# A change to a kernel

A Trainium2 kernel in raw Bass. Each change is traced through the code before it is run; then its result is given, and at the end why.

## The inputs

From the reference program:

~~~python
D_MODEL = 1024
BATCH = 1
SEQ = 512
DEPTH = 2
GRID_W = 64
CTX_LEN = 256
N_MIXERS = 2
GLA_HEADS = 4
GLA_DK = D_MODEL // 2
GLA_DV = D_MODEL
GLA_HEAD_K = GLA_DK // GLA_HEADS
GLA_HEAD_V = GLA_DV // GLA_HEADS
GLA_GATE_RANK = 16
GLA_TAU = 16.0
GLA_CHUNK = 64
LRU_WIDTH = D_MODEL
LRU_BLOCKS = 4
LRU_BLOCK = LRU_WIDTH // LRU_BLOCKS
LRU_C = 8.0
CONV_W = 4
CONV_LEFT = 2
FFN_HIDDEN = -(-8 * D_MODEL // (3 * 256)) * 256
EPS = 1e-6
kernel_name = "hybrid_gla_rglru_prefix_dit"
_drawn_inputs = setup_inputs
def setup_inputs(seed: int = 0) -> dict:
    key = jax.random.key(seed)
    ks = list(jax.random.split(key, 32))
    n_gla = (DEPTH + 1) // 2
    n_lru = DEPTH // 2
    D = D_MODEL
    nrm = lambda k, shape, s: jax.random.normal(k, shape, jnp.float32) * s
    u_a = jax.random.uniform(ks[21], (n_lru, 2, LRU_WIDTH), jnp.float32, 0.9, 0.999)
    s_root = u_a ** (1.0 / LRU_C)
    return {
        'x': nrm(ks[0], (BATCH, SEQ, D), 1.0),
        'c': nrm(ks[1], (BATCH, D), 1.0),
        'ctx': nrm(ks[2], (BATCH, CTX_LEN, D), 1.0),
        'c_ctx': nrm(ks[3], (D,), 1.0),
        'norm_mix_g': 1.0 + nrm(ks[4], (DEPTH, D), 0.1),
        'norm_ffn_g': 1.0 + nrm(ks[5], (DEPTH, D), 0.1),
        'w_mod': nrm(ks[6], (DEPTH, D, 6 * D), D ** -0.5),
        'b_mod': nrm(ks[7], (DEPTH, 6 * D), 0.02),
        'gla_w_in': nrm(ks[8], (n_gla, D, 2 * GLA_DK + 2 * GLA_DV), D ** -0.5),
        'gla_gate_w1': nrm(ks[9], (n_gla, 2, D, GLA_GATE_RANK), D ** -0.5),
        'gla_gate_w2': nrm(ks[10], (n_gla, 2, GLA_GATE_RANK, GLA_DK), GLA_GATE_RANK ** -0.5),
        'gla_gate_b': nrm(ks[11], (n_gla, 2, GLA_DK), 0.5),
        'gla_head_norm_g': 1.0 + nrm(ks[12], (n_gla, GLA_HEAD_V), 0.1),
        'gla_w_out': nrm(ks[13], (n_gla, GLA_DV, D), GLA_DV ** -0.5),
        'lru_w_in': nrm(ks[14], (n_lru, D, 2 * LRU_WIDTH), D ** -0.5),
        'lru_conv_w': nrm(ks[15], (n_lru, CONV_W, LRU_WIDTH), CONV_W ** -0.5),
        'lru_conv_b': nrm(ks[16], (n_lru, LRU_WIDTH), 0.02),
        'lru_gate_a_w': nrm(ks[17], (n_lru, 2, LRU_BLOCKS, LRU_BLOCK, LRU_BLOCK), LRU_BLOCK ** -0.5),
        'lru_gate_a_b': nrm(ks[18], (n_lru, 2, LRU_WIDTH), 0.1),
        'lru_gate_x_w': nrm(ks[19], (n_lru, 2, LRU_BLOCKS, LRU_BLOCK, LRU_BLOCK), LRU_BLOCK ** -0.5),
        'lru_gate_x_b': nrm(ks[20], (n_lru, 2, LRU_WIDTH), 0.1),
        'lru_lambda': jnp.log(s_root) - jnp.log1p(-s_root),
        'lru_w_out': nrm(ks[22], (n_lru, LRU_WIDTH, D), LRU_WIDTH ** -0.5),
        'ffn_w1': nrm(ks[23], (DEPTH, D, FFN_HIDDEN), D ** -0.5),
        'ffn_w3': nrm(ks[24], (DEPTH, D, FFN_HIDDEN), D ** -0.5),
        'ffn_w2': nrm(ks[25], (DEPTH, FFN_HIDDEN, D), FFN_HIDDEN ** -0.5),
        'final_norm_g': 1.0 + nrm(ks[26], (D,), 0.1),
    }
def setup_inputs(seed=0):
    import zlib
    import numpy as np
    out = dict(_drawn_inputs(seed))
    spreads = {}
    factors = {'lru_gate_a_b': 4.921}
    for name, (base, spread) in spreads.items():
        noise = np.random.default_rng([zlib.crc32(name.encode()), seed]).standard_normal(out[name].shape)
        drawn = base * np.exp(spread * noise) if base else spread * noise
        out[name] = __import__('jax').numpy.asarray(drawn.astype(out[name].dtype))
    for name, factor in factors.items():
        out[name] = (out[name] * factor).astype(out[name].dtype)
    return out
~~~

## The kernel

This version passes the check below. Parts that the changes do not touch are left out, as marked.

~~~python
from contextlib import ExitStack, contextmanager
import concourse.bass as bass
from concourse import mybir
P = 128
F32 = mybir.dt.float32
F32R = mybir.dt.float32r
BF16 = mybir.dt.bfloat16
I32 = mybir.dt.int32
ALU = mybir.AluOpType
ACT = mybir.ActivationFunctionType
LAT, CTX = 512, 256
TOK = LAT + CTX
D = 1024
KT = D // P
HEADS = 4
CHUNK = 64
# ... lines 17 to 29 left out
BOTH = [(0, 0, LAT), (1, LAT, CTX)]
ONLY_LAT = [(0, 0, LAT)]
Q_TURN = 0
Q_STAT = [[4, 58], [0, 0]]
# ... lines 34 to 39 left out
Q_STAT[0][1] = Q_OUT0 + 4
Q_FFN0 = Q_STAT[0][1] + 1
FFN_DUOS = sum(n + 4 for _, n in FFN_PARTS)
Q_STAT[1][0] = Q_FFN0 + FFN_DUOS
# ... lines 44 to 46 left out
Q_STAT[1][1] = Q_OUT1 + 4
# ... lines 48 to 59 left out
SEC_FIRST = [1, 0]
SEC_HEAD = 2
V_BMOD, V_NMIX, V_NFFN = 0, 96, 112
V_C, V_GB, V_HN, V_CW, V_CB, V_BA, V_BX, V_LAM, V_END = 0, 16, 24, 26, 58, 66, 82, 98, 114
class Steps:
    def __init__(self, eng, sem):
        self.eng, self.sem, self.base, self.k, self.i, self.per = eng, sem, 0, 0, 0, 0
    def mark(self, ins):
        ins.then_inc(self.sem, 1)
        self.k += 1
    def wait(self):
        self.eng.wait_ge(self.sem, self.base + self.i * self.per + self.k)
# ... lines 72 to 82 left out
def build(nc, x, c, ctx_in, c_ctx, norm_mix_g, norm_ffn_g, w_mod, b_mod, gla_w_in, gla_gate_w1, gla_gate_w2,
# ... lines 84 to 86 left out
    with es:
# ... lines 88 to 93 left out
        def place(name, shape, dt, offset):
            return nc.alloc_sbuf_tensor_at(name, shape, dt, offset=offset)
        KB = 1024
        X_AT, A_AT, H_AT = region(24 * KB), region(48 * KB), region(48 * KB)
        W_AT, M_AT, T_AT = region(48 * KB), region(8 * KB), region(24 * KB)
# ... lines 99 to 103 left out
        xres = place("xres", [P, KT, TOK], F32, X_AT)
        a_hi = place("a_hi", [P, KT, TOK], F32R, A_AT)
        a_lo = place("a_lo", [P, KT, TOK], F32R, A_AT + 24 * KB)
        h_hi = place("h_hi", [P, 8, TOK], F32R, H_AT)
        h_lo = place("h_lo", [P, 8, TOK], F32R, H_AT + 24 * KB)
        raw = [place(f"raw{b}", [P, 8, 256], F32, W_AT + 8 * KB * b) for b in range(2)]
# ... lines 110 to 115 stand in the diff
        sq = [place(f"sq{b}", [P, 2, TOK], F32, T_AT + 6 * KB * b) for b in range(2)]
        sqsum = place("sqsum", [P, TOK], F32, T_AT + 12 * KB)
        rinv = place("rinv", [P, TOK], F32, T_AT + 15 * KB)
        normed = [place(f"normed{b}", [P, TOK], F32, T_AT + 18 * KB + 3 * KB * b) for b in range(2)]
        o_all = place("o_all", [P, 8, TOK], F32, H_AT)
        t_low = place("t_low", [64, TOK], F32, H_AT + 18 * KB)
        gate2 = place("gate2", [64, 2, P], F32, H_AT + 22 * KB)
# ... lines 123 to 154 left out
        ident = small("ident", [P, P])
# ... lines 156 to 159 left out
        cs = small("cs", [P, KT, 2])
# ... lines 161 to 164 left out
        lw = small("lw", [P, 4, 16])
# ... lines 166 to 169 left out
        vec_psum = es.enter_context(nc.psum_tensor("vec_psum", [P, 512], F32))
        mod_psum = es.enter_context(nc.psum_tensor("mod_psum", [P, 512], F32))
        def sem(name):
            return es.enter_context(nc.semaphore(name))
        consts_made, pads_made = sem("consts_made"), sem("pads_made")
        vec_loaded, x_loaded = sem("vec_loaded"), sem("x_loaded")
        first_loaded = [sem(f"first_loaded{b}") for b in range(2)]
        vec_turned, vec_ready, cs_ready = sem("vec_turned"), sem("vec_ready"), sem("cs_ready")
# ... lines 178 to 184 stand in the diff
        act_step, dve_step = sem("act_step"), sem("dve_step")
        squared, summed, scaled, hi_split, a_ready = (sem("squared"), sem("summed"), sem("scaled"),
                                                      sem("hi_split"), sem("a_ready"))
        z_logged, cum_ready, exps_ready = sem("z_logged"), sem("cum_ready"), sem("exps_ready")
        o_squared, o_summed, rinv_ready, gated = (sem("o_squared"), sem("o_summed"), sem("rinv_ready"),
                                                  sem("gated"))
        hid_ready = sem("hid_ready")
        conv_done, u_ready, sig_done, tanh_done, a_sq, factor, root, scanned, lruc_ready = (
            sem("conv_done"), sem("u_ready"), sem("sig_done"), sem("tanh_done"), sem("a_sq"), sem("factor"),
            sem("root"), sem("scanned"), sem("lruc_ready"))
        u_rounded = sem("u_rounded")
        y_rooted, final_g_loaded, stored = sem("y_rooted"), sem("final_g_loaded"), sem("stored")
        l_exp, l_w = sem("l_exp"), sem("l_w")
# ... lines 198 to 203 left out
        def half(i):
            if isinstance(i, tuple):
                base, per, reg = i
# ... lines 207 to 209 left out
        def whole(i):
            return i[0] + i[1] * i[2] if isinstance(i, tuple) else i
        def plus(i, k):
            return (i[0] + k, i[1], i[2]) if isinstance(i, tuple) else i + k
        def par(i):
            return (i[0] if isinstance(i, tuple) else i) % 2
        def wait_done(eng, q):
            eng.wait_ge(duo_done, whole(q) + 1)
        def wait_moved(eng, q):
# ... lines 219 to 224 stand in the diff
        def _(sp):
            def raw_free(ch):
                if isinstance(ch, tuple) or ch >= 2:
                    sp.wait_ge(lo_ready, whole(ch) - 1)
            def load(ch, first, second):
                raw_free(ch)
                for dst, src in (first, second):
                    sp.dma_start(dst, src).then_inc(raw_loaded[par(ch)], 16)
# ... lines 233 to 237 left out
            def mod_pieces(u, layer, col, pieces=range(8)):
                v = w_mod[layer].rearrange("(k p) n -> p k n", p=P)
                for p in pieces:
                    sp.wait_ge(mod_used, whole(u) + p + 1)
                    sp.dma_start(mod_ring[p % 2][:], v[:, :, bass.ds(col + p * P, P)]).then_inc(mod_loaded[p % 2], 16)
            def mod_section(s, pieces=range(8)):
                mod_pieces(8 * (s - SEC_HEAD), s // 6, (s % 6) * D, pieces)
            def rows(dst, src):
                sp.dma_start(dst, src).then_inc(vec_loaded, 16)
# ... lines 247 to 259 left out
            sp.dma_start(x_rows[:, 0:4], x[0].rearrange("(t p) n -> p t n", p=P)).then_inc(x_loaded, 16)
            sp.dma_start(x_rows[:, 4:6], ctx_in[0].rearrange("(t p) n -> p t n", p=P)).then_inc(x_loaded, 16)
            sp.wait_ge(pads_made, 1)
# ... lines 263 to 270 stand in the diff
                load(ch, (r[:, :, 0:P], qk[:, :, 0, bass.ds(h * P, P)]), (r[:, :, P:2 * P], qk[:, :, 1, bass.ds(h * P, P)]))
                columns(plus(ch, 1), gla_w_in[0], 2 * LAT + 256 * h)
            def gate2_load(h):
                for d in range(2):
                    sp.dma_start(gate2[32 * d:32 * d + RANK, d], gla_gate_w2[0, d, :, bass.ds(h * P, P)]
                                 ).then_inc(gate2_loaded, 16)
            head_loads(C_HEAD, 0)
            sp.wait_ge(gate2_zeroed, 1)
            gate2_load(0)
            with sp.Fori(0, HEADS - 1) as h:
                head_loads((C_HEAD + 2, 2, h), h + 1)
                sp.wait_ge(duo_done, Q_HEAD + 1 + PER_HEAD * h)
# ... lines 283 to 319 left out
            for n in range(4):
# ... lines 321 to 328 left out
                for d in range(2):
                    for m, w in enumerate((ga, gx)):
                        sp.dma_start(r[:, 4 * d + 2 * m:4 * d + 2 * m + 2], w[d, n]
                                     ).then_inc((raw_loaded[par(ch + 2)], gates_loaded)[m], 16)
# ... lines 333 to 338 left out
            sp.wait_ge(mod_used, 2 + 8 * 10)
            sp.dma_start(final_g[:], final_norm_g.partition_broadcast(P)).then_inc(final_g_loaded, 16)
            y_dram = out[0].rearrange("(t p) n -> t p n", p=P)
            for t in range(4):
                wait_moved(sp, Q_FINAL + t)
                sp.dma_start(y_dram[t], y_rows[t][:]).then_inc(stored, 16)
            sp.wait_ge(stored, 64)
        @block.gpsimd
        def _(pool):
# ... lines 348 to 365 left out
            def low(ch, cols=256):
                b = par(ch)
                pool.wait_ge(hi_ready, whole(ch) + 1)
# ... lines 369 to 375 left out
        def _(pe):
            def duo_wait(q):
                if isinstance(q, tuple) or q >= 2:
                    pe.wait_ge(duo_moved[par(q)], half(q))
            def chunk_wait(ch):
                pe.wait_ge(hi_ready, whole(ch) + 1)
                pe.wait_ge(lo_ready, whole(ch) + 1)
            def tile_out(ps, t, part, n):
                return ps[:, t, 0:n] if part == 0 else ps[:, 2, t * CTX:t * CTX + n]
            def tile_pair(ch, q, parts, act_hi, act_lo, rows=8, ready=None, pieces=None, cols=(0, 1), k0=0,
# ... lines 386 to 388 left out
                ps, hi, lo = duo(par(q)), w_hi[par(ch)], w_lo[par(ch)]
                by_row = by_row and ready is not None
                order = [(t, k) for k in range(rows) for t in cols] if by_row else [(t, k) for t in cols for k in range(rows)]
                for n_, (t, k) in enumerate(order):
# ... lines 393 to 398 left out
                    for part, s, n in parts:
                        begin = first and not (by_row and part == 1 and t != cols[0])
                        pe.matmul(tile_out(ps, t, part, n), wh, act_hi[:, k, s:s + n], start=begin, stop=False,
                                  skip_group_check=True)
                    for part, s, n in parts:
                        pe.matmul(tile_out(ps, t, part, n), wh, act_lo[:, k, s:s + n], start=False, stop=False,
                                  skip_group_check=True)
                    for part, s, n in parts:
                        mm = pe.matmul(tile_out(ps, t, part, n), wl, act_hi[:, k, s:s + n], start=False, stop=last,
                                       skip_group_check=True)
                return mm
# ... lines 410 to 431 stand in the diff
                for part, s, w in parts:
                    mm = pe.matmul(tile_out(duo(q), 0, part, w), ones[:], src[:, s:s + w], start=True, stop=True)
                mm.then_inc(duo_done, 1)
            pe.wait_ge(consts_made, 1)
            pe.wait_ge(vec_loaded, 16 * 12)
            pe.transpose(vec_psum[:, 0:P], vec_rows[:, 0], ident[:])
            pe.transpose(vec_psum[:, P:P + V_END], vec_rows[0:V_END, 1], ident[0:V_END, 0:V_END]).then_inc(vec_turned, 1)
            pe.wait_ge(x_loaded, 32)
            for i in range(4):
                q = Q_TURN + i
                duo_wait(q)
                for t in range(2):
                    f = 2 * i + t
                    for tau in range(TT):
                        dst = (duo(q)[:, t, tau * P:(tau + 1) * P] if tau < 4
                               else duo(q)[:, 2, t * CTX + (tau - 4) * P:t * CTX + (tau - 3) * P])
                        mm = pe.transpose(dst, x_rows[:, tau, f * P:(f + 1) * P], ident[:])
# ... lines 449 to 463 stand in the diff
                q0 = (Q_HEAD, PER_HEAD, h)
                pe.wait_ge(gate2_loaded, 32 * h + 32)
                duo_wait(q0)
                for d in range(2):
                    for part, s, n in BOTH:
                        mm = pe.matmul(tile_out(duo(par(q0)), d, part, n), gate2[:, d], t_low[:, s:s + n], start=True, stop=True,
                                       skip_group_check=True)
                mm.then_inc(duo_done, 1)
                ch = (C_HEAD, 2, h)
                tile_pair(ch, plus(q0, 1), BOTH, a_hi, a_lo).then_inc(duo_done, 1)
# ... lines 474 to 477 left out
                for tau in range(TT):
                    dst = duo(par(qv))[:, tau // 2, (tau % 2) * 256:(tau % 2) * 256 + 256]
                    for k in range(KT):
# ... lines 481 to 483 left out
                        mm = pe.matmul(dst, al, hi[:, k], start=False, stop=k == KT - 1, skip_group_check=True)
                mm.then_inc(duo_done, 1)
                sec = (SEC_HEAD, 1, h)
                mod_piece(sec, 0)
                wait_moved(pe, plus(q0, 1))
                qt = plus(q0, 3)
                duo_wait(qt)
                for j in range(12):
                    d, tau = j // 6, j % 6
                    mm = pe.transpose(duo(par(qt))[:, j // 4, (j % 4) * P:(j % 4 + 1) * P],
                                      k_end[:, d, tau * P:(tau + 1) * P], ident[:])
                mm.then_inc(duo_done, 1)
                mod_piece(sec, 1)
                qa = plus(q0, 4)
                duo_wait(qa)
                for j in range(12):
                    d, tau = j // 6, j % 6
                    mm = pe.matmul(duo(par(qa))[:, j // 4, (j % 4) * P:(j % 4 + 1) * P],
                                   k_inv[:, d, tau * P:(tau + 1) * P], q_dec[:, d, tau * P:(tau + 1) * P],
# ... lines 503 to 508 stand in the diff
                    qu = plus(q0, 5 + g)
                    duo_wait(qu)
                    for s, n in enumerate(chunks):
                        r = CHUNK * (n % 2)
                        mm = pe.matmul(state_psum(qu, s),
# ... lines 514 to 520 stand in the diff
                wait_moved(pe, qa)
                qo = plus(q0, 9)
                duo_wait(qo)
                for tau in range(TT):
                    for v in range(2):
                        c0 = (tau % 2) * 256 + v * P
                        dst = duo(par(qo))[:, tau // 2, c0:c0 + P]
                        pe.matmul(dst, v_tok[:, tau, v * P:(v + 1) * P], att[:, tau], start=True, stop=False,
                                  skip_group_check=True)
                        mm = pe.matmul(dst, v_tok[:, tau, v * P:(v + 1) * P], att[:, 6 + tau], start=False,
                                       stop=False, skip_group_check=True)
                        for n in (2 * tau, 2 * tau + 1):
                            for d in range(2):
                                s = STATE_BEFORE[d][n]
                                if s is not None:
                                    mm = pe.matmul(duo(par(qo))[:, tau // 2, c0 + CHUNK * (n % 2):c0 + CHUNK * (n % 2) + CHUNK],
                                                   states[:, s, v * P:(v + 1) * P],
# ... lines 538 to 553 stand in the diff
                                  ready=a_wait(("out", layer)) if b == 0 else None).then_inc(duo_done, 1)
            def ffn(layer, parts):
# ... lines 556 to 562 stand in the diff
                        tile_pair((ch, 2, i), (q, 2, i), parts, a_hi, a_lo,
                                  ready=a_wait(("prep", layer, 1)) if part == 0 else None).then_inc(duo_done, 1)
# ... lines 565 to 572 left out
            def mod_pair(s, half_):
                for p in range(4 * half_, 4 * half_ + 4):
                    mod_piece(s, p)
            project_out(0, BOTH)
# ... lines 577 to 583 stand in the diff
                    tile_pair(ch, q0, BOTH, a_hi, a_lo, ready=a_wait(("prep", 1, 0)) if b == 0 else None
                              ).then_inc(duo_done, 1)
                    tile_pair(plus(ch, 1), plus(q0, 1), ONLY_LAT, a_hi, a_lo,
                              pieces=lambda p: mod_piece(9, (2 * b + p, 4, i))).then_inc(duo_done, 1)
                    pe.wait_ge(u_ready, 2 * i + b + 1)
# ... lines 589 to 594 stand in the diff
            wait_moved(pe, Q_FINAL - 1)
            for t in range(4):
                q = Q_FINAL + t
                duo_wait(q)
                for f in range(KT):
                    mm = pe.transpose(duo(q)[:, f // 4, (f % 4) * P:(f % 4 + 1) * P], xres[:, f, t * P:(t + 1) * P],
                                      ident[:])
                mm.then_inc(duo_done, 1)
        @block.scalar
        def _(act):
            steps = Steps(act, act_step)
            def high(ch, q_before, cols=256):
# ... lines 607 to 612 left out
                act.activation(w_hi[b][:, :, 0:cols], raw[b][:, :, 0:cols], ACT.Copy).then_inc(hi_ready, 1)
            def part_psum(q, part):
                ps = duo(par(q))
                return ps[:, 0:2, :] if part == 0 else ps[:, 2, :].rearrange("p (t n) -> p t n", t=2)
            def tile_psum(q, t, part):
                ps = duo(par(q))
                return ps[:, t, :] if part == 0 else ps[:, 2, t * CTX:(t + 1) * CTX]
            def square(pair, n, width):
                if not isinstance(pair, tuple) and pair >= 2 or isinstance(pair, tuple) and pair[0] >= 2:
                    act.wait_ge(summed, whole(pair) - 1)
                act.activation(sq[par(pair)][:, :, 0:width], xres[:, bass.ds(2 * whole(n), 2), 0:width], ACT.Square
                               ).then_inc(squared, 1)
            def prep(layer, which, parts):
                n = 2 * layer + which
                q = Q_STAT[layer][which]
                wait_done(act, q)
                for part, s, w in parts:
                    ins = act.activation(rinv[:, s:s + w], tile_psum(q, 0, part), ACT.Sqrt, bias=eps[:, 0:1],
                                         scale=1.0 / D)
                    if part == parts[-1][0]:
                        moved(ins, q)
                sec = 6 * layer + 3 * which
                if n == 0:
                    act.wait_ge(mod_ready, 2)
                for m in range(KT):
                    act.wait_ge(scaled, 8 * n + m + 1)
                    for part, s, w in parts:
                        dst, src = a_hi[:, m, s:s + w], normed[m % 2][:, s:s + w]
                        if part == 0 and (layer, which) == (1, 0):
                            dst = dst.rearrange("p (c r) -> p r c", r=ROWS)
# ... lines 643 to 653 stand in the diff
                steps.mark(act.activation(xres[:, 2 * i:2 * i + 2, 0:LAT], part_psum(q, 0), ACT.Copy))
                moved(act.activation(xres[:, 2 * i:2 * i + 2, LAT:TOK], part_psum(q, 1), ACT.Copy), q)
            for i in range(4):
                wait_moved(act, Q_TURN + i)
# ... lines 658 to 666 stand in the diff
            high(2, Q_T)
            with steps.loop(HEADS, 10) as h:
                q0 = (Q_HEAD, PER_HEAD, h)
                wait_done(act, q0)
                for d in range(2):
                    for part, s, n in BOTH:
# ... lines 673 to 687 left out
                act.activation(decay[:, 1], bcum[:, 1, 0::CHUNK], ACT.Exp, scale=1.0 / TAU).then_inc(exps_ready, 1)
                ch = (C_HEAD, 2, h)
                act.wait_ge(exps_ready, h + 1)
                wait_done(act, plus(q0, 2))
                moved(act.activation(v_tok[:].rearrange("p t n -> p (t n)"),
                                     duo(par(q0))[:].rearrange("p b n -> p (b n)"), ACT.Copy), plus(q0, 2))
                wait_done(act, plus(q0, 3))
                moved(act.activation(k_tok[:].rearrange("p t n -> p (t n)"),
# ... lines 696 to 701 stand in the diff
                steps.mark(act.activation(o_all[:, bass.ds(2 * h, 1)].rearrange("p o (t n) -> p (o t) n", n=P), src[:, 0],
                                          ACT.Copy))
                moved(act.activation(o_all[:, bass.ds(2 * h + 1, 1)].rearrange("p o (t n) -> p (o t) n", n=P), src[:, 1],
                                     ACT.Copy), qo)
# ... lines 706 to 710 left out
            for h in range(HEADS):
                wait_done(act, Q_NORM + h)
                for part, s, n in BOTH:
                    ins = act.activation(o_rinv[:, h, s:s + n], tile_psum(Q_NORM + h, 0, part), ACT.Sqrt,
                                         bias=eps[:, 0:1], scale=1.0 / 256)
                    if part:
# ... lines 717 to 722 stand in the diff
                act.activation(silu_g[h % 2][:, :, 0:LAT], part_psum(q, 0), ACT.Silu)
                moved(act.activation(silu_g[h % 2][:, :, LAT:TOK], part_psum(q, 1), ACT.Silu), q)
                high(C_G + h + 2, q)
            def split_out(layer, parts):
# ... lines 727 to 730 left out
                for m in range(KT):
                    if m % 2 == 0:
                        act.wait_ge(gated if layer == 0 else scanned, m // 2 + 1 + layer)
                    act.activation(a_hi[:, m, 0:width], src[:, m, 0:width], ACT.Copy).then_inc(hi_split, 1)
                c0, q0 = (C_OUT0, Q_OUT0) if layer == 0 else (C_OUT1, Q_OUT1)
# ... lines 736 to 744 left out
            def ffn(layer, parts):
                ch, q = (C_FFN0, Q_FFN0) if layer == 0 else (C_FFN1, Q_FFN1)
                for part, (first, n) in enumerate(FFN_PARTS):
# ... lines 748 to 763 left out
                    else:
                        with act.Fori(0, 2) as i:
                            for b in range(2):
# ... lines 767 to 774 stand in the diff
                    q0, ch, n = (Q_LRU + 6 * b, 12, i), (C_LRU + 3 * b, 6, i), 2 * i + b
                    wait_done(act, q0)
                    steps.mark(act.activation(u_pad[:, :, 2:2 + LAT], part_psum(q0, 0), ACT.Copy))
                    moved(act.activation(u_pad[:, :, 2 + LAT + GAP:2 + UW], part_psum(q0, 1), ACT.Copy), q0)
                    act.wait_ge(gates_loaded, 32 * n + 32)
                    high(plus(ch, 2), q0)
                    act.wait_ge(conv_done, n + 1)
                    act.wait_ge(scanned, n + 1)
                    steps.mark(act.activation(u_hi[:, :, 0:LAT], u_conv[:, :, 0:LAT], ACT.Copy))
                    act.activation(u_hi[:, :, LAT:TOK], u_conv[:, :, LAT + GAP:UW], ACT.Copy).then_inc(u_rounded, 1)
# ... lines 785 to 790 stand in the diff
                            q = plus(q0, 2 + 2 * d + g)
                            col = (V_BX if g else V_BA) + 8 * d
                            wait_done(act, q)
                            for t in range(2):
                                for part, s, w in BOTH:
                                    ins = act.activation(gates_r[:, 2 * d + g, t, s:s + w], tile_psum(q, t, part),
                                                         ACT.Sigmoid, bias=vec[:, 1, bass.ds(col + 2 * n + t, 1)])
# ... lines 798 to 801 left out
                            if g == 1:
                                wait_moved(act, plus(q0, 2 + 2 * d))
                                if d == 0:
                                    wait_done(act, plus(q0, 5))
                                for t in range(2):
                                    steps.mark(act.activation(scan_h[d][:, t], gates_r[:, 2 * d, t], ACT.Tanh,
                                                              scale=lru_c[:, 0, bass.ds(8 * d + 2 * n + t, 1)]))
                    steps.wait()
                    for d in range(2):
                        for t in range(2):
                            steps.mark(act.activation(gates_r[:, 2 * d, t], gates_r[:, 2 * d, t], ACT.Exp,
                                                      scale=lru_c[:, 1, bass.ds(8 * d + 2 * n + t, 1)]))
# ... lines 814 to 816 left out
                        act.activation(u_conv[:, :, 0:TOK], gates_r[:, 2 * d], ACT.Square).then_inc(a_sq, 1)
                    for d in range(2):
# ... lines 819 to 825 stand in the diff
                q = Q_FINAL + t
                wait_done(act, q)
                steps.link(act.activation(y_junk[:], duo(q)[:, 0:2, :].rearrange("p b n -> p (b n)"), ACT.Square,
                                          accum_out=ysum[:, 0, t:t + 1]))
                act.activation(ysum[:, 1, t:t + 1], ysum[:, 0, t:t + 1], ACT.Sqrt, bias=eps[:, 0:1], scale=1.0 / D
                               ).then_inc(y_rooted, 1)
        @block.vector
        def _(dve):
            steps = Steps(dve, dve_step)
            def part_psum(q, part):
                ps = duo(par(q))
                return ps[:, 0:2, :] if part == 0 else ps[:, 2, :].rearrange("p (t n) -> p t n", t=2)
            def tile_psum(q, t, part):
# ... lines 839 to 849 stand in the diff
                dve.wait_ge(squared, whole(pair) + 1)
                for t in range(2):
                    ins = dve.tensor_tensor(sqsum[:, 0:width], sqsum[:, 0:width], sq[par(pair)][:, t, 0:width], ALU.add)
                    if t == 0:
                        steps.link(ins)
                ins.then_inc(summed, 1)
                dve.wait_ge(summed, whole(pair) + 1)
            def clear_sum():
                steps.link(dve.memset(sqsum[:], 0.0))
            def prep(layer, which, parts):
                n = 2 * layer + which
                width = parts[-1][1] + parts[-1][2]
                g = vec[:, 0, (V_NMIX if which == 0 else V_NFFN) + 8 * layer:][:, 0:8]
                sec = 6 * layer + 3 * which
                dve.wait_ge(mod_ready, [1, 6, 8, 11][n])
                steps.link(dve.scalar_tensor_tensor(out=gain[:, n], in0=mod[:, sec + 1], scalar=1.0,
                                                    in1=g.unsqueeze(2).broadcast_to([P, 8, 2]), op0=ALU.add,
                                                    op1=ALU.mult))
                if n == 0:
                    section(1, SEC_FIRST[1])
                wait_moved(dve, Q_STAT[layer][which])
                steps.link(dve.reciprocal(rinv[:, 0:width], rinv[:, 0:width]))
                if n == 0:
                    dve.wait_ge(mod_ready, 2)
                def scale(m):
                    if m >= 2:
                        dve.wait_ge(hi_split, HI_SPLIT[n] + m - 1)
                    for part, s, w in parts:
                        ins = dve.scalar_tensor_tensor(out=normed[m % 2][:, s:s + w], in0=xres[:, m, s:s + w],
                                                       scalar=gain[:, n, m, part:part + 1], in1=rinv[:, s:s + w],
                                                       op0=ALU.mult, op1=ALU.mult)
                    ins.then_inc(scaled, 1)
                scale(0)
                for m in range(KT):
                    if m + 1 < KT:
                        if m >= 1:
                            dve.wait_ge(a_ready, 8 * A_ORDER[("prep", layer, which)] + m)
                        scale(m + 1)
                    dve.wait_ge(hi_split, HI_SPLIT[n] + m + 1)
                    for part, s, w in parts:
                        dst, hi, src = a_lo[:, m, s:s + w], a_hi[:, m, s:s + w], normed[m % 2][:, s:s + w]
                        if part == 0 and (layer, which) == (1, 0):
                            dst = dst.rearrange("p (c r) -> p r c", r=ROWS)
                            hi = hi.rearrange("p (c r) -> p r c", r=ROWS)
                            src = src.rearrange("p (r c) -> p r c", r=ROWS)
                        ins = dve.scalar_tensor_tensor(out=dst, in0=src, scalar=mod[:, sec, m, part:part + 1],
                                                       in1=hi.bitcast(F32), op0=ALU.add, op1=ALU.subtract)
                    ins.then_inc(a_ready, 1)
            dve.wait_ge(vec_turned, 1)
            steps.mark(dve.tensor_copy(vec[:, 0], vec_psum[:, 0:P]))
            dve.tensor_copy(vec[:, 1, 0:V_END], vec_psum[:, P:P + V_END]).then_inc(vec_ready, 1)
# ... lines 901 to 905 left out
            dve.tensor_tensor(lw[:, 3], lw[:, 1], lw[:, 2], ALU.add).then_inc(l_w, 1)
# ... lines 907 to 909 left out
                steps.mark(dve.tensor_copy(xres[:, 2 * i:2 * i + 2, 0:LAT], part_psum(q, 0)))
                moved(dve.tensor_copy(xres[:, 2 * i:2 * i + 2, LAT:TOK], part_psum(q, 1)), q)
# ... lines 912 to 917 stand in the diff
            steps.link(dve.tensor_tensor(lw[:, 0], lw[:, 0], lw[:, 2], ALU.mult))
            steps.link(dve.tensor_tensor(lw[:, 2], lw[:, 0], lw[:, 0], ALU.mult))
            steps.link(dve.tensor_scalar(lw[:, 3], lw[:, 2], 1.0 / 15, 1.0 / 13, ALU.mult, ALU.add))
            for odd in (11, 9, 7, 5, 3, 1):
                steps.link(dve.tensor_tensor(lw[:, 3], lw[:, 3], lw[:, 2], ALU.mult))
                steps.link(dve.tensor_scalar(lw[:, 3], lw[:, 3], 1.0 / odd, None, ALU.add))
            steps.link(dve.tensor_tensor(lw[:, 3], lw[:, 3], lw[:, 0], ALU.mult))
            steps.link(dve.scalar_tensor_tensor(out=lw[:, 0], in0=lw[:, 3], scalar=2.0, in1=lw[:, 1], op0=ALU.mult,
# ... lines 926 to 935 stand in the diff
                q0 = (Q_HEAD, PER_HEAD, h)
                dve.wait_ge(z_logged, h + 1)
# ... lines 938 to 1015 left out
            def project_out(layer, parts):
                for m in range(KT):
                    split_low(layer, m, parts[-1][1] + parts[-1][2])
                q0 = Q_OUT0 if layer == 0 else Q_OUT1
# ... lines 1020 to 1025 stand in the diff
                if pair is not None:
                    clear_sum()
# ... lines 1028 to 1076 left out
            dve.wait_ge(a_ready, 8 * (A_ORDER[("prep", 1, 0)] + 1))
# ... lines 1078 to 1081 left out
            with steps.loop(2, 44) as i:
                for b in range(2):
# ... lines 1084 to 1105 left out
                    for d in range(2):
                        wait_moved(dve, plus(q0, 3 + 2 * d))
# ... lines 1108 to 1134 left out
                    steps.link(dve.tensor_tensor(scan_h[0][:, :, 0:LAT], scan_h[0][:, :, 0:LAT], scan_h[1][:, :, 0:LAT],
                                                 ALU.add))
# ... lines 1137 to 1143 stand in the diff
            ffn(1, ONLY_LAT)
            dve.wait_ge(final_g_loaded, 16)
# ... lines 1146 to 1160 left out
SUMMED = [4, 8, 12, 16]
# ... lines 1162 to 1181 left out
~~~

## The check

Each version is built for the chip and then run in the instruction-level simulator with its race detector on. The run must end, and the outputs must be finite and agree with the reference within bounds. A version can fail by a data race, a semaphore race, a deadlock, NaN or inf, wrong values, a read of memory that it has not written, or a refusal by the build. The simulator fills memory that was never written with NaN and refuses most reads of bytes that still belong to an earlier tile. The race detector takes semaphore waits and drains, with what follows from them, as order. Queue order serves between TensorE's matmuls and transposes, except in the row-tile case below; on another engine it does not order a compute instruction's write after an earlier compute instruction's read, whatever the distance. It also counts as data races, when nothing orders them, two engines on one PSUM bank and 32-partition quadrant, reads included; two matmuls from different row tiles of one tiling mode into one bank and quadrant; and two Pool instructions in which different Q7 cores both read or both write the same 16 partitions, the cores being counted from each operand's start partition. A wait on an engine's compute instruction covers its earlier compute instructions. Most reads of SBUF or PSUM bytes last written under another tensor's name are refused, padding included.

## Change 1, to the kernel above

~~~diff
--- before.py
+++ after.py
@@ -110,6 +110,8 @@
         w_hi = [place(f"w_hi{b}", [P, 8, 256], F32R, W_AT + 8 * KB * (2 + b)) for b in range(2)]
         w_lo = [place(f"w_lo{b}", [P, 8, 256], F32R, W_AT + 8 * KB * (4 + b)) for b in range(2)]
         mod_ring = [place(f"mod_ring{b}", [P, 8, P], F32, M_AT + 4 * KB * b) for b in range(2)]
+        sec_rows = place("sec_rows", [2, 512], F32, H_AT + 46 * KB)
+        first_rows = place("first_rows", [2, D], F32, T_AT + 18 * KB)
         mod_first = [place("mod_first0", [P, 8, D], F32, H_AT), place("mod_first1", [P, 8, D], F32, A_AT)]
         vec_rows = place("vec_rows", [P, 2, P], F32, A_AT + 32 * KB)
         x_rows = place("x_rows", [P, TT, D], F32, T_AT)
@@ -178,7 +180,8 @@
         raw_loaded = [sem(f"raw_loaded{b}") for b in range(2)]
         hi_ready, lo_ready = sem("hi_ready"), sem("lo_ready")
         mod_loaded = [sem(f"mod_loaded{b}") for b in range(2)]
-        mod_used, mod_ready = sem("mod_used"), sem("mod_ready")
+        mod_used, mod_rowed, mod_turned, mod_ready = (sem("mod_used"), sem("mod_rowed"), sem("mod_turned"),
+                                                      sem("mod_ready"))
         gate2_zeroed, gate2_loaded, gates_loaded = sem("gate2_zeroed"), sem("gate2_loaded"), sem("gates_loaded")
         duo_done = sem("duo_done")
         duo_moved = [sem(f"duo_moved{b}") for b in range(2)]
@@ -219,6 +222,8 @@
             eng.wait_ge(duo_moved[par(q)], half(q) + 1)
         def moved(ins, q):
             ins.then_inc(duo_moved[par(q)], 1)
+        def turn_column(s):
+            return 256 + 16 * (not isinstance(s, tuple) and s == 10)
         A_READY = {key: KT * n for key, n in A_ORDER.items()}
         block = es.enter_context(nc.Block())
         @block.sync
@@ -263,8 +268,9 @@
             g1 = gla_gate_w1[0].rearrange("d (k p) r -> d p k r", p=P)
             load(C_GATE1, (raw[0][:, :, 0:RANK], g1[0]), (raw[0][:, :, 32:32 + RANK], g1[1]))
             for b, sec in enumerate(SEC_FIRST):
-                sp.dma_start(mod_first[b][:], w_mod[0].rearrange("(k p) n -> p k n", p=P)[:, :, sec * D:(sec + 1) * D]
-                             ).then_inc(first_loaded[b], 16)
+                for k in range(0, KT, 2):
+                    sp.dma_start(mod_first[b][:, k:k + 2], w_mod[0].rearrange("(k p) n -> p k n", p=P)[
+                        :, k:k + 2, sec * D:(sec + 1) * D]).then_inc(first_loaded[b], 16)
             qk = gla_w_in[0, :, 0:2 * LAT].rearrange("(k p) (s n) -> p k s n", p=P, s=2)
             def head_loads(ch, h):
                 r = raw[par(ch)]
@@ -410,22 +416,26 @@
             def a_wait(key):
                 return lambda k: pe.wait_ge(a_ready, A_READY[key] + k + 1)
             def mod_piece(s, p):
-                if isinstance(s, tuple):
-                    u = (8 * (s[0] - SEC_HEAD) + p, 8, s[2])
-                else:
-                    u = plus(p, 8 * (s - SEC_HEAD))
-                heads = isinstance(s, tuple)
-                ps = mod_psum if heads or s % 2 == 0 else vec_psum
-                if p == 0 or isinstance(p, tuple) and p[0] == 0:
-                    pe.wait_ge(mod_ready, whole(s) if heads else (s if s == 6 else s - 1))
+                u = plus(p, 8 * (s - SEC_HEAD)) if not isinstance(s, tuple) else (8 * (s[0] - SEC_HEAD) + p, 8, s[2])
+                if p in (0, 4) or isinstance(p, tuple) and p[0] in (0, 4):
+                    pe.wait_ge(mod_rowed, 2 * whole(s) + (p // 4 if not isinstance(p, tuple) else p[2]))
+                    if p == 0 and isinstance(s, tuple):
+                        pe.wait_ge(mod_ready, 2)
                 pe.wait_ge(mod_loaded[par(p)], 16 * (half(u) + 1))
+                at_ = P * (p % 4 if not isinstance(p, tuple) else p[0])
                 for k in range(KT):
-                    mm = pe.matmul(ps[:, bass.ds(2 * whole(p), 2)], mod_ring[par(p)][:, k], cs[:, k], start=k == 0,
+                    mm = pe.matmul(mod_psum[0:2, at_:at_ + P], cs[:, k], mod_ring[par(p)][:, k], start=k == 0,
                                    stop=k == KT - 1, skip_group_check=True)
                 mm.then_inc(mod_used, 1)
-            def mod_section(s):
-                for p in range(8):
-                    mod_piece(s, p)
+            def turn(s, h):
+                reg = isinstance(h, tuple)
+                pe.wait_ge(mod_rowed, 2 * whole(s) + (h[2] if reg else h) + 1)
+                c0 = turn_column(s) + 8 * (h[2] if reg else h)
+                for p in range(4):
+                    out_ = vec_psum[:, bass.ds(c0 + 2 * p, 2)]
+                    mm = pe.matmul(out_, sec_rows[:, p * P:(p + 1) * P], ident[0:2, 0:2], start=True, stop=True,
+                                   skip_group_check=True)
+                mm.then_inc(mod_turned, 1)
             def rms_sum(q, parts, src, ready, n):
                 pe.wait_ge(ready, n)
                 duo_wait(q)
@@ -449,15 +459,22 @@
                 mm.then_inc(duo_done, 1)
             pe.wait_ge(cs_ready, 1)
             for b in range(2):
-                pe.wait_ge(first_loaded[b], 16)
                 if b:
-                    pe.wait_ge(mod_ready, 1)
-                for m in range(8):
-                    for k in range(KT):
-                        mm = pe.matmul(mod_psum[:, 2 * m:2 * m + 2], mod_first[b][:, k, m * P:(m + 1) * P], cs[:, k],
-                                       start=k == 0, stop=k == KT - 1, skip_group_check=True)
+                    pe.wait_ge(mod_ready, b)
+                for k in range(KT):
+                    pe.wait_ge(first_loaded[b], 16 * (k // 2 + 1))
+                    for n, ps in enumerate((mod_psum, vec_psum)):
+                        mm = pe.matmul(ps[0:2, :], cs[:, k], mod_first[b][:, k, n * 512:(n + 1) * 512], start=k == 0,
+                                       stop=k == KT - 1, skip_group_check=True)
                 mm.then_inc(mod_used, 1)
-            rms_sum(Q_STAT[0][0], BOTH, sqsum, summed, SUMMED[0])
+                if b == 0:
+                    rms_sum(Q_STAT[0][0], BOTH, sqsum, summed, SUMMED[0])
+                pe.wait_ge(mod_rowed, 2 * b + 2)
+                for p in range(8):
+                    mm = pe.matmul(mod_psum[:, 2 * p:2 * p + 2], first_rows[:, p * P:(p + 1) * P], ident[0:2, 0:2],
+                                   start=True, stop=True, skip_group_check=True)
+                    if p % 4 == 3:
+                        mm.then_inc(mod_turned, 1)
             tile_pair(C_GATE1, Q_T, BOTH, a_hi, a_lo, ready=a_wait(("prep", 0, 0)), cols=(0,)).then_inc(duo_done, 1)
             wait_moved(pe, Q_T)
             with pe.Fori(0, HEADS) as h:
@@ -503,6 +520,8 @@
                                    start=True, stop=True, skip_group_check=True)
                 mm.then_inc(duo_done, 1)
                 mod_piece(sec, 2)
+                mod_piece(sec, 3)
+                pe.wait_ge(mod_ready, whole(sec))
                 wait_moved(pe, qt)
                 wait_moved(pe, qv)
                 for g, (d, chunks) in enumerate(STATE_GROUPS):
@@ -514,7 +533,11 @@
                                        k_tok[r:r + CHUNK, d * 6 + n // 2], v_tok[r:r + CHUNK, n // 2],
                                        start=True, stop=True, skip_group_check=True)
                     mm.then_inc(duo_done, 1)
-                    mod_piece(sec, 3 + g)
+                    if g == 1:
+                        wait_moved(pe, plus(q0, 5))
+                        turn(sec, 0)
+                    if g >= 1:
+                        mod_piece(sec, 3 + g)
                 mod_piece(sec, 7)
                 for g in range(4):
                     wait_moved(pe, plus(q0, 5 + g)) if g >= 2 else None
@@ -538,16 +561,20 @@
                                                    q_dec[:, d, n * CHUNK:(n + 1) * CHUNK], start=False,
                                                    stop=n % 2 == 1 and d == 1, skip_group_check=True)
                 mm.then_inc(duo_done, 1)
+                turn(sec, 1)
             for h in range(HEADS):
                 rms_sum(Q_NORM + h, BOTH, o_sum[h % 2], o_summed, h + 1)
             with pe.Fori(0, 2) as i:
                 for b in range(2):
                     tile_pair((C_G + b, 2, i), (Q_G + b, 2, i), BOTH, a_hi, a_lo,
                               pieces=lambda p: mod_piece(6, (2 * b + p, 4, i))).then_inc(duo_done, 1)
+                turn(6, (0, 1, i))
             def project_out(layer, parts):
                 c0, q0 = (C_OUT0, Q_OUT0) if layer == 0 else (C_OUT1, Q_OUT1)
                 if layer == 1:
-                    mod_section(10)
+                    for h in range(2):
+                        mod_pair(10, h)
+                        turn(10, h)
                 with pe.Fori(0, 2) as i:
                     for b in range(2):
                         tile_pair((c0 + b, 2, i), (q0 + b, 2, i), parts, a_hi, a_lo,
@@ -556,7 +583,9 @@
                 ch, q = (C_FFN0, Q_FFN0) if layer == 0 else (C_FFN1, Q_FFN1)
                 mod_pair(7 if layer == 0 else 11, 0)
                 rms_sum(Q_STAT[layer][1], parts, sqsum, summed, SUMMED[2 * layer + 1])
+                turn(7 if layer == 0 else 11, 0)
                 mod_pair(7 if layer == 0 else 11, 1)
+                turn(7 if layer == 0 else 11, 1)
                 hb = 0 if layer == 0 else FT // 2
                 for part, (first, n) in enumerate(FFN_PARTS):
                     with pe.Fori(0, n // 2) as i:
@@ -577,7 +606,9 @@
             ffn(0, BOTH)
             mod_pair(8, 0)
             rms_sum(Q_STAT[1][0], BOTH, sqsum, summed, SUMMED[2])
+            turn(8, 0)
             mod_pair(8, 1)
+            turn(8, 1)
             with pe.Fori(0, 2) as i:
                 for b in range(2):
                     q0, ch = (Q_LRU + 6 * b, 12, i), (C_LRU + 3 * b, 6, i)
@@ -589,6 +620,7 @@
                     for gi in range(4):
                         tile_pair(plus(ch, 2), plus(q0, 2 + gi), BOTH, u_hi, u_lo, rows=2, k0=2 * gi
                                   ).then_inc(duo_done, 1)
+                turn(9, (0, 1, i))
             project_out(1, ONLY_LAT)
             ffn(1, ONLY_LAT)
             wait_moved(pe, Q_FINAL - 2)
@@ -643,11 +675,16 @@
                             src = src.rearrange("p (r c) -> p r c", r=ROWS)
                         ins = act.activation(dst, src, ACT.Identity, bias=mod[:, sec, m, part:part + 1])
                     ins.then_inc(hi_split, 1)
+                    if n > 0 and m == 0:
+                        row_copy([0, 7, 8, 11][n], 1)
+            def row_copy(s, h):
+                h = h[2] if isinstance(h, tuple) else h
+                act.wait_ge(mod_used, 8 * whole(s) + 4 * h - 10)
+                act.wait_ge(mod_turned, 2 * whole(s) + h)
+                act.activation(sec_rows[:], mod_psum[0:2, :], ACT.Copy).then_inc(mod_rowed, 1)
             act.wait_ge(vec_ready, 1)
             act.activation(cs[:].rearrange("p k v -> p v k"), vec[:, 1, V_C:V_C + 16].rearrange("p (v k) -> p v k", v=2),
                            ACT.Silu).then_inc(cs_ready, 1)
-            act.wait_ge(l_w, 1)
-            act.activation(lw[:, 0], lw[:, 3], ACT.Exp, scale=-1.0).then_inc(l_exp, 1)
             for i in (1, 3):
                 q = Q_TURN + i
                 wait_done(act, q)
@@ -658,9 +695,17 @@
             for n in range(4):
                 square(n, n, TOK)
             high(0, None, P)
+            for b in range(2):
+                act.wait_ge(mod_used, b + 1)
+                if b:
+                    act.wait_ge(mod_turned, 2 * b)
+                for n, ps in enumerate((mod_psum, vec_psum)):
+                    act.activation(first_rows[:, n * 512:(n + 1) * 512], ps[0:2, :], ACT.Copy).then_inc(mod_rowed, 1)
             prep(0, 0, BOTH)
             high(1, None)
             act.preload_act_table_set("natural_log_exp_and_others")
+            act.wait_ge(l_w, 1)
+            act.activation(lw[:, 0], lw[:, 3], ACT.Exp, scale=-1.0).then_inc(l_exp, 1)
             wait_done(act, Q_T)
             steps.mark(act.activation(t_low[:, 0:LAT], duo(Q_T)[0:64, 0, :], ACT.Copy))
             moved(act.activation(t_low[:, LAT:TOK], duo(Q_T)[0:64, 2, 0:CTX], ACT.Copy), Q_T)
@@ -696,6 +741,8 @@
                                      duo(par(plus(q0, 3)))[:].rearrange("p b n -> p (b n)"), ACT.Copy), plus(q0, 3))
                 high(plus(ch, 2), plus(q0, 1))
                 high(plus(ch, 3), plus(q0, 2))
+                row_copy((SEC_HEAD, 1, h), 0)
+                row_copy((SEC_HEAD, 1, h), 1)
                 qo = plus(q0, 9)
                 wait_done(act, qo)
                 src = duo(par(qo))[:].rearrange("p b (t v n) -> p v (b t) n", t=2, v=2)
@@ -717,6 +764,8 @@
                         moved(ins, Q_NORM + h)
             for h in range(HEADS):
                 q = Q_G + h
+                if h % 2:
+                    row_copy(6, h // 2)
                 wait_done(act, q)
                 if h >= 2:
                     act.wait_ge(gated, h - 1)
@@ -767,8 +816,10 @@
                                 high((ch + 2 + b, 2, i), (q + b, 2, i))
                     ch, q = ch + 4, q + 4
             split_out(0, BOTH)
+            row_copy(7, 0)
             prep(0, 1, BOTH)
             ffn(0, BOTH)
+            row_copy(8, 0)
             prep(1, 0, BOTH)
             with steps.loop(2, 44) as i:
                 for b in range(2):
@@ -785,6 +836,8 @@
                     wait_done(act, plus(q0, 1))
                     moved(act.activation(lru_y[:], part_psum(plus(q0, 1), 0), ACT.Gelu_apprx_tanh), plus(q0, 1))
                     high(plus(ch, 3), plus(q0, 1))
+                    if b:
+                        row_copy(9, (0, 1, i))
                     act.wait_ge(lruc_ready, 1)
                     for d in range(2):
                         for g in range(2):
@@ -819,7 +872,10 @@
                         act.wait_ge(factor, 3 * n + 2 + d)
                         act.activation(scan_h[d][:], scan_h[d][:], ACT.Sqrt).then_inc(root, 1)
                     high(plus(ch, 4), plus(q0, 5))
+            for half_ in range(2):
+                row_copy(10, half_)
             split_out(1, ONLY_LAT)
+            row_copy(11, 0)
             prep(1, 1, ONLY_LAT)
             ffn(1, ONLY_LAT)
             for t in range(4):
@@ -839,11 +895,11 @@
                 ps = duo(par(q))
                 return ps[:, t, :] if part == 0 else ps[:, 2, t * CTX:(t + 1) * CTX]
             def section(s, row):
-                dve.wait_ge(mod_used, 8 * whole(s) - 6 if isinstance(s, tuple) else (s + 1 if s < 2 else 8 * s - 6))
+                dve.wait_ge(mod_turned, 2 * whole(s) + 2 if s != 9 else 22)
                 r = whole(row)
-                ps = vec_psum if not isinstance(s, tuple) and s > 6 and s % 2 else mod_psum
+                ps, c0 = (mod_psum, 0) if s in (0, 1) else (vec_psum, turn_column(s))
                 dve.tensor_tensor(mod[:, bass.ds(r, 1)].rearrange("p o m v -> p (o m) v"),
-                                  ps[:, 0:16].rearrange("p (m v) -> p m v", v=2),
+                                  ps[:, c0:c0 + 16].rearrange("p (m v) -> p m v", v=2),
                                   vec[:, 0, bass.ds(V_BMOD + 8 * r, 8)].unsqueeze(2).broadcast_to([P, 8, 2]),
                                   ALU.add).then_inc(mod_ready, 1)
             def add_squares(pair, n, width):
@@ -912,6 +968,10 @@
             clear_sum()
             for n in range(4):
                 add_squares(n, n, TOK)
+            section(0, SEC_FIRST[0])
+            dve.memset(gate2[:], 0.0).then_inc(gate2_zeroed, 1)
+            dve.wait_ge(mod_ready, 1)
+            prep(0, 0, BOTH)
             dve.wait_ge(l_exp, 1)
             steps.link(dve.tensor_scalar(lw[:, 2], lw[:, 0], 2.0, None, ALU.add))
             steps.link(dve.reciprocal(lw[:, 2], lw[:, 2]))
@@ -926,10 +986,6 @@
                                                 op1=ALU.add))
             steps.mark(dve.tensor_scalar(lru_c[:, 0], lw[:, 0], LRU_C, None, ALU.mult))
             dve.tensor_scalar(lru_c[:, 1], lw[:, 0], -LRU_C, None, ALU.mult).then_inc(lruc_ready, 1)
-            section(0, SEC_FIRST[0])
-            dve.memset(gate2[:], 0.0).then_inc(gate2_zeroed, 1)
-            dve.wait_ge(mod_ready, 1)
-            prep(0, 0, BOTH)
             dve.wait_ge(consts_made, 1)
             reset_row = resets[:].rearrange("p n c -> p (n c)")
             with steps.loop(HEADS, 30) as h:
@@ -1020,6 +1076,7 @@
                 if layer == 0:
                     section(6, 6)
                 else:
+                    section(9, 9)
                     section(10, 10)
                 residual_loop(q0, layer, 2, parts, PAIRS[2 * layer + 1], permuted=layer == 1)
             def residual_loop(q0, layer, place_, parts, pair=None, permuted=False):
@@ -1137,7 +1194,6 @@
                     wait_moved(dve, plus(q0, 1))
                     dve.tensor_tensor(lru_o[:, bass.ds(2 * n, 2)], scan_h[0][:, :, 0:LAT], lru_y[:], ALU.mult
                                       ).then_inc(scanned, 1)
-            section(9, 9)
             project_out(1, ONLY_LAT)
             prep(1, 1, ONLY_LAT)
             section(11, 11)
~~~

### Trace

1. The diff, hunk by hunk.
 - Places `sec_rows` [2,512] at H_AT+46K (2 KB) and `first_rows` [2,1024] at T_AT+18K (4 KB).
 - Semaphores `mod_rowed`, `mod_turned` added; `turn_column` gives 256, or 272 for s == 10.
 - SP splits each `mod_first` load into four DMAs of two k, 16 each on `first_loaded[b]`.
 - PE: `mod_piece` makes the condition vector stationary, output `mod_psum[0:2, at_:at_+P]`; new `turn` transposes rows into `vec_psum`.
 - PE first sections: rows in `mod_psum` and `vec_psum`, then 8 turns into `mod_psum`.
 - PE heads, G, out, ffn, LRU: turns placed between pieces.
 - ACT: `row_copy`; `l_exp` moved behind prep(0,0); first row copies.
 - DVE: `section` waits on `mod_turned`; section(0), prep(0,0) moved before the lambda chain; section(9) moved into project_out.

2. Counts of `mod_used`. The first sections add 1 each, so 2; section s piece p makes it 2+8(s-2)+p+1. `row_copy` waits 8s+4h-10: s=2,h=0 gives 6 = 2+4. s=2,h=1 gives 10. s=11,h=1 gives 82 = 2+80. SP's `mod_used >= u+p+1` is unchanged in meaning. These agree.

3. Counts of `mod_rowed` and `mod_turned`. First sections: two row copies per b, so 2 then 4; turns at p=3 and 7, so 2 then 4. For s the h turn waits 2s+h+1: s=2,h=0 needs 5, the first head copy. `mod_piece` at p=0 waits 2s (4), at p=4 waits 2s+1 (5). `row_copy(s,h)` waits `mod_turned >= 2s+h`, that is, the previous turn finished before `sec_rows` is overwritten. All consistent if sections run 2,3,...,11 in order.

4. First sections by hand. PE b=0: matmuls with `cs[:, k]` stationary [128,2], moving 512 fp32 columns, output 2 partitions by one bank: legal. `vec_psum` holds the transposed vectors; DVE reads them into `vec` before `vec_ready`, ACT waits `vec_ready` then raises `cs_ready`, PE waits `cs_ready`. Closed. ACT waits `mod_used >= 1`; the increment sits on the last matmul, which covers the earlier ones. PE then does `rms_sum`, waits `mod_rowed >= 2`, and turns into `mod_psum`, columns 0..15, after ACT's reads of that bank.

5. b=1: PE waits `mod_ready >= 1`, from DVE section(0), which reads `mod_psum` after `mod_turned >= 2`. Then it writes `mod_psum` and `vec_psum`; ACT waits `mod_used >= 2` and `mod_turned >= 2` before overwriting `first_rows`. PE waits `mod_rowed >= 4`, turns; `mod_turned` is 4. DVE section(1) waits 4, and `mod_ready` becomes 2. The next writer of `mod_psum`, piece 0 of section 2, waits `mod_ready >= 2` because s is a tuple. Good.

6. Does the start order deadlock? DVE: section(0) needs `mod_turned` 2, after `rms_sum`, which needs SUMMED[0] = 4 from DVE's `add_squares`, earlier. `duo_wait` for Q_STAT = 4 needs the turn duos moved, earlier on both. Then prep(0,0): `mod_ready >= 1`, gain, section(1) needing `mod_turned` 4. PE reaches b=1 with `mod_ready` 1. ACT copies b=1 before prep(0,0), whose `rinv` Sqrt waits Q_STAT; DVE waits that only after section(1). No cycle.
 The moved lambda chain: DVE raises `l_w` early, ACT waits it after prep(0,0) and raises `l_exp`; DVE waits `l_exp` after its own prep(0,0). ACT's prep needs DVE's `scaled`, which comes before. `lw[:, 1]` to `lw[:, 3]` rest untouched between. Does the intervening `section` upset `Steps`? It uses `mod_ready`, not `steps`.

7. ACT at `high(1)` and Q_T: `t_low` comes after `l_exp`. DVE's `gate2_zeroed` still precedes the head loop. `gate2` sits at H_AT+22K, inside `mod_first0` (H_AT, 32 KB). The memset follows section(0), which waits `mod_turned >= 2`, behind the b=0 matmuls. `t_low` at H_AT+18K follows too.

8. Space under new names. `first_rows` is T_AT+18K to 22K, over `normed0` (18–21K) and `normed1` (21–24K). `x_rows` [P, 6, 1024] fp32 is 24 KB at T_AT, so `first_rows` overlies `x_rows` tau 4 and 5. ACT writes it after `mod_used >= 1`, behind PE's transposes. `sq` is 0–12K, `sqsum` 12–15K, `rinv` 15–18K: no clash. DVE then writes `normed0` in scale(0), after section(1) saw `mod_turned` 4, raised by PE's last read of `first_rows`; ordered. ACT's writes precede via `mod_rowed`. Closed.

9. `sec_rows` at H_AT+46K to 48K: which tensors live there? `h_lo` is [P,8,768] at H_AT+24K, 24 KB, so row 7 covers 45–48K, and `sec_rows` occupies columns 256..767 of `h_lo[:, 7]` on partitions 0 and 1. `h_lo` is the FFN hidden's low part, written within ffn. During ffn(0) `row_copy(7, 1)` runs in prep(0,1) at m == 0, before ACT's ffn. PE turns (7,1) before the ffn duos. DVE writes `h_lo` only after ffn duos done, hence after PE's turn. Afterwards `row_copy(8, 0)` overwrites `h_lo` row 7 after ffn(0): its wait is `mod_used >= 54`, with PE's mod_pair(8,0) issued after ffn's matmuls. PE completes in order, so the reads are over. Does FFN's hidden reach row 7? FT = 22 tiles in parts; the write is DVE's or Pool's, PE having waited `hid_ready`. Ordered.
 Whether the head-time tensors on lines 123–153 overlap H_AT+46K is not printed; a [P,8,256]-like tensor there cannot be ruled out.

10. `turn` in the heads: `vec_psum` is it also `state_psum` or a `duo` bank? PSUM: duos are two of three banks, plus `vec_psum`, `mod_psum`: 8 banks. `state_psum(qu, s)` is left out (lines 198–203); STATE_GROUPS has four groups over 22 states or so, 6 states of 256 columns fill 3 banks, so six per group would fit in the duo alone. The old code wrote sections 7, 9, 11 into `vec_psum` and not the heads' ones, which leaves open a use there; the printed `wait_moved(pe, plus(q0, 5))` before `turn(sec, 0)` at g == 1 and `pe.wait_ge(mod_ready, whole(sec))` before g = 0 look like guards for a shared bank. 

11. Bank hazard on `vec_psum`, by section. Turn (s,0) writes columns 256..263 while DVE may read section s-1 there. Heads: PE waits `mod_ready >= s` before g = 0; `mod_ready` counts sections 0..s-1, so section s-1 was read. `turn(sec,1)` follows. Section 6: DVE's section(5) read must precede `turn(6,0)`; the only `mod_ready` wait in `mod_piece` is for tuple s. Chain: the head loop's section(5) on DVE, then `o_summed` by DVE, on which `rms_sum(Q_NORM)` waits; if section(5) lies inside the loop it is earlier on DVE. Closed if so.

12. Section 7: DVE section(6) is in project_out before `residual_loop`; PE's `turn(7,0)` follows `rms_sum` on `summed`, raised by DVE after section(6). Section 8: section(7) must be read before `turn(8,0)`; `rms_sum` Q_STAT[1][0] needs `summed` from ffn(0)'s residual, after DVE prep(0,1) which waits `mod_ready` 6... DVE's section(7), if after prep like the printed `prep(1, 1); section(11, 11)`, precedes that. Section 9's turns, in the LRU loop at `turn(9,(0,1,i))`, need section(8) read: PE's `u_ready`/`tile_pair` on later DVE work closes it.

13. Section 10 is turned at column 272 before DVE's section(9) read. PE: `mod_pair(10,0)`, `turn(10,0)` writes `vec_psum` columns 272+, on quadrants 0–3.14. That write collides with nothing: `section` for s == 9 waits `mod_turned >= 22` = 2·10+2, after all of section 10's turns. Bits cleared by start=True leave the data of columns 256..271.

15. Back to the split loads. SP issues four DMAs per b with no wait between: `for k in range(0, KT, 2): ... .then_inc(first_loaded[b], 16)`. PE waits `first_loaded[b], 16 * (k // 2 + 1)`: k=0 needs 16, k=2 needs 32, k=4 needs 48, k=6 needs 64. Can 16 be met by increments other than DMA 0's? The Trainium skill's page on DMA says a DMA's 16 is a sum of increments from up to 16 independently finishing engines, completion is not FIFO per issuing engine, and when DMAs in flight share one semaphore an early engine of a later DMA can fill the count. Here all four are in flight: nine increments of DMA 0 and seven of DMA 1 reach 16 while seven engines' share of `mod_first[b][:, 0:2]` is still missing.

16. Does another line close it? `cs_ready` and `mod_ready` say nothing of these loads. Other multi-DMA semaphores, such as `vec_loaded` 16·12, `x_loaded` 32 and `gate2_loaded` 32h+32, wait for full totals. The old code had one DMA and one wait of 16 per b. Only the wait of 64 is sound; those of 16, 32 and 48 are each open to increments of different DMAs.

17. Weighing. Counters of rows and turns agree, first rows and `normed` are ordered by `mod_turned` 4, and unseen layout stays open. The partial waits on `first_loaded` are met by unordered increments on every build, and the detector judges ordering rather than luck. It is met early, before any head. The forecast is a semaphore race at PE's first wait, with the data race on `mod_first` its consequence.

Verdict before the run: it fails with a semaphore race (chance of passing: 6 in 100).

### Result

The version failed with a semaphore race.

~~~text
SemaphoreRace: PE (I-982) waits for semaphore $104 first_loaded0 >= 16, which can be met by SP (I-144) (incremented it to 16) and also by SP (I-147) (incremented it to 64): on hardware the wait may pass after either.
~~~

## Trying a fix

Steps 15 and 16 found this. PE (I-982) is the k = 0 wait on `first_loaded0 >= 16`; SP (I-144) and SP (I-147) are the first and last of four unordered loads that take it to 16 and 64. Each load needs its own semaphore; waiting once for 64 would lose the overlap.

~~~diff
--- before.py
+++ after.py
@@ -176,5 +176,5 @@
         consts_made, pads_made = sem("consts_made"), sem("pads_made")
         vec_loaded, x_loaded = sem("vec_loaded"), sem("x_loaded")
-        first_loaded = [sem(f"first_loaded{b}") for b in range(2)]
+        first_loaded = [[sem(f"first_loaded{b}_{j}") for j in range(KT // 2)] for b in range(2)]
         vec_turned, vec_ready, cs_ready = sem("vec_turned"), sem("vec_ready"), sem("cs_ready")
         raw_loaded = [sem(f"raw_loaded{b}") for b in range(2)]
@@ -271,5 +271,5 @@
                 for k in range(0, KT, 2):
                     sp.dma_start(mod_first[b][:, k:k + 2], w_mod[0].rearrange("(k p) n -> p k n", p=P)[
-                        :, k:k + 2, sec * D:(sec + 1) * D]).then_inc(first_loaded[b], 16)
+                        :, k:k + 2, sec * D:(sec + 1) * D]).then_inc(first_loaded[b][k // 2], 16)
             qk = gla_w_in[0, :, 0:2 * LAT].rearrange("(k p) (s n) -> p k s n", p=P, s=2)
             def head_loads(ch, h):
@@ -463,5 +463,5 @@
                     pe.wait_ge(mod_ready, b)
                 for k in range(KT):
-                    pe.wait_ge(first_loaded[b], 16 * (k // 2 + 1))
+                    pe.wait_ge(first_loaded[b][k // 2], 16)
                     for n, ps in enumerate((mod_psum, vec_psum)):
                         mm = pe.matmul(ps[0:2, :], cs[:, k], mod_first[b][:, k, n * 512:(n + 1) * 512], start=k == 0,
~~~

Each of the eight semaphores receives 16 from one DMA only, so its wait at 16 covers exactly the two k slices that the next matmuls read. The patch adds six semaphores, likely within the limit. The row and turn counts agree by the trace. What remains is the unseen layout: a tensor of the heads or of the recurrent loop over `sec_rows`, a state group in `vec_psum`, or a left-out use of `first_loaded`. These leave a moderate risk. Chance of passing: 77 in 100.

The patched version passed the check.

The run confirms that one semaphore per load satisfies the race detector; the patched version was not run on a chip. The patch cures the fault and adds no order beyond what the matmuls need: the split into four loads stays, and each wait still covers one pair of k slices. It costs six more semaphores. The layout risks in the forecast rested on left-out lines, and none of them failed the check.

## Why change 1 failed

The Trainium skill's DMA page gives the rule: each 16 is a sum of +1 writes by engines that finish independently, so DMAs in flight need a semaphore each, or a wait for their whole sum. Before the change each b had one DMA, and its wait for 16 was that whole sum. A chip could be harmed: the same page reports stale reads on trn2 when two DMAs in flight shared one semaphore.

The trace in hindsight. The forecast before change 1 was run was right in verdict and place; steps 15 and 16 decided it, and they hold. The data race on `mod_first` expected in step 17 has the same cause, and the patched version passes without it. In step 13, "quadrants 0–3.14" is a slip of writing for quadrants 0–3. Steps 9 to 12 lean on left-out lines, and step 10's reading of `state_psum` is a guess. The patched version leaves those lines alone and passes, so the check finds no fault there.

To carry over. When one DMA is split into several that raise the same semaphore, check every wait below the full total: increments of 16 from DMAs in flight together mix, so each needs its own semaphore or a wait for the whole sum.
